# A change to a kernel

A Trainium2 kernel in raw Bass. Each change is traced through the code before it is run; then its result is given, and at the end why.

## The inputs

From the reference program:

~~~python
D_MODEL = 1024
BATCH = 1
SEQ = 256
DEPTH = 2
CHUNK = 64
PLE_DIM = 256
EPS = 1e-6
N_EVEN = (DEPTH + 1) // 2
N_ODD = DEPTH // 2
MIX_WIDTH = D_MODEL
A_HEADS = 8
A_HEAD_DIM = MIX_WIDTH // 2 // A_HEADS
A_WIDTH = A_HEADS * A_HEAD_DIM
GMLP_BLOCK = 128
B_WIDTH = MIX_WIDTH - A_WIDTH
CONV_W = 3
AB_IN = 2 * A_WIDTH + 3 * B_WIDTH
C_HEAD_DIM = 128
C_HEADS = D_MODEL // C_HEAD_DIM
C_WIDTH = C_HEADS * C_HEAD_DIM
D_FF = ((8 * D_MODEL // 3 + 127) // 128) * 128
N_EXPERTS = 8
TOP_K = 2
E_FF = 7 * D_MODEL // 2
kernel_name = "hybrid_gmlp_shortconv_hgrn2_moe_trunk"
_drawn_inputs = setup_inputs
def setup_inputs(seed: int = 0) -> dict:
    key = jax.random.key(seed)
    ks = iter(jax.random.split(key, 32))
    f32 = jnp.float32
    def nrm(shape, scale):
        return jax.random.normal(next(ks), shape, f32) * scale
    return {
        "x": nrm((BATCH, SEQ, D_MODEL), 1.0),
        "p": nrm((DEPTH, BATCH, SEQ, PLE_DIM), 1.0),
        "norm_g": 1.0 + nrm((DEPTH, 4, D_MODEL), 0.1),
        "w_in_ab": nrm((N_EVEN, D_MODEL, AB_IN), D_MODEL ** -0.5),
        "a_ln_g": 1.0 + nrm((N_EVEN, A_WIDTH), 0.1),
        "a_ln_b": nrm((N_EVEN, A_WIDTH), 0.1),
        "a_ws": nrm((N_EVEN, A_HEADS, GMLP_BLOCK, GMLP_BLOCK), GMLP_BLOCK ** -0.5),
        "a_bs": 1.0 + nrm((N_EVEN, A_HEADS, GMLP_BLOCK), 0.1),
        "b_conv": nrm((N_EVEN, CONV_W, B_WIDTH), CONV_W ** -0.5),
        "w_out_ab": nrm((N_EVEN, MIX_WIDTH, D_MODEL), MIX_WIDTH ** -0.5),
        "ffn_w_gu": nrm((N_EVEN, D_MODEL, 2 * D_FF), D_MODEL ** -0.5),
        "ffn_w_down": nrm((N_EVEN, D_FF, D_MODEL), D_FF ** -0.5),
        "w_in_c": nrm((N_ODD, D_MODEL, 4 * C_WIDTH), D_MODEL ** -0.5),
        "lb_param": nrm((DEPTH, C_WIDTH), 0.5),
        "c_onorm_g": 1.0 + nrm((N_ODD, C_WIDTH), 0.1),
        "w_out_c": nrm((N_ODD, C_WIDTH, D_MODEL), C_WIDTH ** -0.5),
        "w_router": nrm((N_ODD, D_MODEL, N_EXPERTS), D_MODEL ** -0.5),
        "b_router": nrm((N_ODD, N_EXPERTS), 0.01),
        "e_w_gu": nrm((N_ODD, N_EXPERTS, D_MODEL, 2 * E_FF), D_MODEL ** -0.5),
        "e_w_down": nrm((N_ODD, N_EXPERTS, E_FF, D_MODEL), E_FF ** -0.5),
        "ple_w_proj": nrm((DEPTH, PLE_DIM, D_MODEL), PLE_DIM ** -0.5),
        "ple_w_gate": nrm((DEPTH, D_MODEL, D_MODEL), D_MODEL ** -0.5),
    }
def setup_inputs(seed=0):
    import zlib
    import numpy as np
    out = dict(_drawn_inputs(seed))
    spreads = {}
    factors = {}
    for name, (base, spread) in spreads.items():
        noise = np.random.default_rng([zlib.crc32(name.encode()), seed]).standard_normal(out[name].shape)
        drawn = base * np.exp(spread * noise) if base else spread * noise
        out[name] = __import__('jax').numpy.asarray(drawn.astype(out[name].dtype))
    for name, factor in factors.items():
        out[name] = (out[name] * factor).astype(out[name].dtype)
    return out
~~~

## The kernel

This version passes the check below. Parts that the changes do not touch are left out, as marked.

~~~python
from contextlib import ExitStack
import concourse.bass as bass
from concourse import mybir
ALU = mybir.AluOpType
ACT = mybir.ActivationFunctionType
AXX = mybir.AxisListType.X
F32 = mybir.dt.float32
F32R = mybir.dt.float32r
BF16 = mybir.dt.bfloat16
I32 = mybir.dt.int32
U8 = mybir.dt.uint8
P = 128
# ... lines 13 to 16 left out
N = 512
EPS = 1e-6
V_N00, V_N02, V_N10, V_N12, V_LB0, V_LB1, V_ABS, V_CONV, V_ON, V_COLS = 0, 8, 16, 24, 32, 40, 48, 56, 68, 76
def trunk(nc, x_d, pT_d, columns_d, norm_g, w_in_ab, a_ln_g, a_ln_b, wsT_d, w_out_ab, ffn_w_gu,
# ... lines 21 to 23 left out
    T = SEQ // P
    KT = D // P
    HK = KT // 2
    FF = ffn_w_down.shape[1]
    FB = FF // 256
    E = e_w_down.shape[1]
    EF = e_w_down.shape[2]
    EU = EF // N
    ITEM = 6 * EU
    CAP = 96
    MAIN = 4 * CAP
    XTRA = T * P * 2 // (CAP + 1)
    assert 3 * CAP >= T * P
# ... lines 37 to 43 left out
    G_PLE0 = G_FFN + 3 * FB
    G_INC = G_PLE0 + 5
    G_OUTC = G_INC + 16
    G_MOE = G_OUTC + 4
    assert G_MOE % RING == 0 and ITEM % RING == 0 and G_MOE % RAW == 0
    with ExitStack() as ctx:
        def sb(name, shape, dt=F32):
            return ctx.enter_context(nc.sbuf_tensor(name, shape, dt))
        def sem(name):
            return ctx.enter_context(nc.semaphore(name))
# ... lines 54 to 60 left out
        gain = sb("gain", [P, D])
# ... lines 62 to 64 left out
        SC = sb("SC", [P, 9 * 1024 + 8])
        ident = sb("ident", [P, P])
        ident16 = sb("ident16", [P, P], BF16)
        ones = sb("ones", [P, P], BF16)
        before = sb("before", [P, P], BF16)
# ... lines 70 to 86 left out
        PS = ctx.enter_context(nc.psum_tensor("PS", [P, 8, N], F32))
# ... lines 88 to 103 left out
        PAIRS = (FB - 3) // 2 - 1
# ... lines 105 to 109 left out
        hh = junk[:, :].bitcast(F32)[:, N:2 * N]
# ... lines 111 to 139 left out
        pick = spare[:, 108:108 + 2 * T].bitcast(BF16).rearrange("p (t a k) -> p t a k", a=2, k=2)
# ... lines 141 to 145 left out
        xe = gain[:, 0:KT * CAP].rearrange("p (k c) -> p k c", c=CAP)
# ... lines 147 to 149 left out
        sel16 = SC[:, 4 * 1024 + T * P:4 * 1024 + T * P + T * P // 2].bitcast(BF16).rearrange("p (t c) -> p t c", t=T)
# ... lines 151 to 161 left out
        wr_scaled, total_done = sem("wr_scaled"), sem("total_done")
        xT_psum, xT_act, xT_ready = sem("xT_psum"), sem("xT_act"), sem("xT_ready")
        xn_ready = sem("xn_ready")
        ss_ready, rstd_ready = sem("ss_ready"), sem("rstd_ready")
        mean_ready, y_rstd_ready = sem("mean_ready"), sem("y_rstd_ready")
        y_squared = sem("y_squared")
        x_ready, y_half = sem("x_ready"), sem("y_half")
        v_gelu, vn_ready, xb_ready, c_ready, bg_ready, u_ready = (
            sem("v_gelu"), sem("vn_ready"), sem("xb_ready"), sem("c_ready"), sem("bg_ready"), sem("u_ready"))
        cT_psum, cT_ready, bgT_psum, yb_ready, gm_done, ya_ready = (
            sem("cT_psum"), sem("cT_ready"), sem("bgT_psum"), sem("yb_ready"), sem("gm_done"), sem("ya_ready"))
        yT_psum, ybT_ready, yb_act, ya_act, yaT_ready = sem("yT_psum"), sem("ybT_ready"), sem("yb_act"), sem("ya_act"), sem("yaT_ready")
        silu_done, h_ready, cur_step = sem("silu_done"), sem("h_ready"), sem("cur_step")
        hT_psum, hT_act, hT_ready = sem("hT_psum"), sem("hT_act"), sem("hT_ready")
        pT_act, pT_ready = sem("pT_act"), sem("pT_ready")
        gate_act = sem("gate_act")
        f_evac, q_evac, i_evac, g_evac = (
            sem("f_evac"), sem("q_evac"), sem("i_evac"), sem("g_evac"))
        fT_psum, fT_act, k_ready, qT_psum, qT_act = (
            sem("fT_psum"), sem("fT_act"), sem("k_ready"), sem("qT_psum"), sem("qT_act"))
        qk_ready, at_done, attn_ready, gate_half = sem("qk_ready"), sem("at_done"), sem("attn_ready"), sem("gate_half")
        o_done, o_sq, o_ready = sem("o_done"), sem("o_sq"), sem("o_ready")
        met, fifth_done = sem("met"), sem("fifth_done")
        exp_ask, exp_done = sem("exp_ask"), sem("exp_done")
        lg_done, lg_max, lg_exp, sel_cnt, cnt_done, table_ready = (
            sem("lg_done"), sem("lg_max"), sem("lg_exp"), sem("sel_cnt"), sem("cnt_done"), sem("table_ready"))
# ... lines 188 to 193 stand in the diff
            sem("rows_zero"), sem("rows_psum"), sem("dst_ready"), sem("y_evac"), sem("rows_written"), sem("y_loaded"),
            sem("y_seen"))
        rank_ready, acc_scaled = sem("rank_ready"), sem("acc_scaled")
        dve_step, pool_step = sem("dve_step"), sem("pool_step")
        stored = sem("stored")
        more_raw = [area(k, 2) for k in (2, 5, 7)]
        def raw_slot(g):
            return g % RAW if g < G_MOE else g % RING
        def raw_part(g, s):
            k = raw_slot(g)
            return raw[:, k, s * HW:(s + 1) * HW] if k < RAW else more_raw[k - RAW][:, s * HW:(s + 1) * HW]
        def raw_count(g, turns):
            if g < G_MOE:
                return turns * (16 * RING // RAW) + 16 * (g // RAW + 1)
            return turns * 16 + 16 * ((g - G_MOE) // RING + 1 + (G_MOE // RAW if g % RING < RAW else 0))
        def tile_bank(t, final):
            return 4 - 3 * t if final else 4 + 2 * t
        embed_banks = ((0, 1, 2, 3), (0, 3, 6, 7))
        GATHERED = (6, 7, 2, 5)
        Y_OUT, Y_FFN, Y_PLE0, Y_OUTC, Y_MOE, Y_PLE1 = 0, 2, 5, 7, 9, 10
        ROOT = D ** -0.5
        assert ROOT == 2.0 ** -5
        def o_bank(t):
            return 4 + 2 * t
        def level_bank(n):
# ... lines 219 to 232 left out
        def _(sp):
            def load(g, src, turns=0, first=False):
                back = RAW if g < G_MOE or first else RING
                for s in range(2):
                    part = slice(s * HW, (s + 1) * HW)
                    if g >= RAW:
                        free = lo_done if g < G_MOE or first else used
# ... lines 240 to 260 left out
            with sp.Fori(0, (FB - 1) // 2) as it:
# ... lines 262 to 264 left out
            load_down(G_PLE0 - 1, FB - 1)
# ... lines 266 to 282 left out
            def unit_gu(g, e, u, turns, first=False):
                for q in range(4):
                    if first and q == RAW:
                        sp.wait_ge(o_ready, T)
                    src = e_w_gu[bass.ds(e, 1), bass.ds(u * 4 + q, 1), :, :]
                    load(g + q, src.rearrange("e g p n -> p (e g n)"), turns, first and q < RAW)
            def unit_down(g, e, u, turns):
                for j in range(2):
                    for s in range(2):
                        src = dn[bass.ds(e, 1), bass.ds(u * (N * D) + (2 * j + s) * P * D, P * D)]
                        sp.wait_ge(used, turns * 2 * RING + (2 * (g + j - RING) + s + 1))
                        sp.dma_start(raw_part(g + j, s), src.rearrange("e (p m) -> p (e m)", p=P)).then_inc(
                            raw_full[raw_slot(g + j)][s], 16)
            def load_item(i, e, following):
                with sp.Fori(0, EU - 1) as u:
                    unit_gu(G_MOE + 4, e, u + 1, i * EU + u)
                    unit_down(G_MOE + 8, e, u, i * EU + u)
                if following is not None:
                    unit_gu(G_MOE + ITEM - 2, following, 0, i * EU)
                    unit_down(G_MOE + ITEM + 2, e, EU - 1, i * EU)
                else:
                    unit_down(G_MOE + ITEM - 2, e, EU - 1, i * EU)
                    load_proj(1, G_MOE + ITEM, i * EU)
            unit_gu(G_MOE, 0, 0, 0, True)
            sp.wait_ge(x_ready, x_count(3, T - 1, 1))
            with sp.Fori(0, E - 1) as i:
# ... lines 309 to 311 left out
            with sp.If(last_item > E - 1):
                with sp.Fori(E - 1, last_item) as i:
# ... lines 314 to 318 left out
            load_gate(1, G_MOE + 1, last_item * EU + EU)
# ... lines 320 to 326 left out
        def _(pool):
# ... lines 328 to 332 left out
            step(pool.memset(ident[:, :], 0.0))
            step(pool.affine_select(out=ident[:, :], in_=ident[:, :], compare_op=ALU.not_equal, fill=1.0, base=0,
# ... lines 335 to 387 left out
            def write_rows(i):
                pool.wait_ge(dst_ready, i + 1)
                pool.wait_ge(y_evac, i + 1)
                pool.sem_inc(y_seen, 1)
                pool.indirect_dma_start(ybuf[:, :], bass.IndirectOffsetOnAxis(ap=dst[0:CAP, :], axis=0), yo[0:CAP, :],
                                        None).then_inc(rows_written, 16)
            def fetch_rows(i):
                pool.wait_ge(src_ready, i + 1)
                pool.wait_ge(gat_done, i * 2 + 4)
                pool.sem_inc(y_seen, 1)
                pool.indirect_dma_start(xg_rows[0:CAP, :], None, xbuf[:, :],
                                        bass.IndirectOffsetOnAxis(ap=origin[0:CAP, :], axis=0)).then_inc(x_rows, 16)
# ... lines 400 to 403 left out
            with pool.Fori(1, last_item) as i:
# ... lines 405 to 407 left out
            pool.wait_ge(rows_written, last_item * 16 + 16)
            pool.wait_ge(gat_done, last_item * 2 + 4)
            pool.sem_inc(y_seen, 1)
            pool.dma_start(acc, ybuf[0:SEQ, :].rearrange("(t p) n -> p t n", p=P)).then_inc(y_loaded, 16)
            pool.dma_start(xn[:, :, :], ybuf[SEQ:ROWS, :].rearrange("(t p) n -> p t n", p=P)).then_inc(y_loaded, 16)
            pool.wait_ge(used, last_item * (EU * 2 * RING) + (2 * (G_MOE + ITEM - 4)))
            pool.sem_inc(y_seen, 1)
# ... lines 415 to 418 left out
        def _(pe):
            def split_matmul(out, a_hi, a_lo, b_hi, b_lo, start, stop):
                pe.matmul(out, a_hi, b_hi, start=start, stop=False, skip_group_check=True)
                pe.matmul(out, a_lo, b_hi, start=False, stop=False, skip_group_check=True)
                return pe.matmul(out, a_hi, b_lo, start=False, stop=stop, skip_group_check=True)
            banks_of = ((0, 1), (2, 3), (4, 5), (6, 7), (4, 6), (5, 7), (4, 1), (5, 2))
            OUT, OUT_FINAL = 4, 6
            def part(g, s, t, pair, h, first, last):
                for j in (2 * s, 2 * s + 1):
                    r = slice(j * N, (j + 1) * N)
                    tok = slice(t * P, (t + 1) * P)
                    m = split_matmul(PS[:, banks_of[pair][t], :], xT_hi[:, HK * h + j, tok], xT_lo[:, HK * h + j, tok],
                                     w_hi[:, g % RING, r], w_lo[:, g % RING, r],
                                     first and j == 0, last and j == HK - 1)
                return m
            def half_granule(g, pair, h, first, last, turns=0):
                for s in range(2):
                    pe.wait_ge(lo_done, turns * 2 * RING + (2 * g + s + 1))
                    for t in range(T):
                        m = part(g, s, t, pair, h, first, last)
                    m.then_inc(used, 1)
            def seg(g, pair, h, t, first, last, ready=None, closing=False, turns=0):
                if ready is not None:
                    pe.wait_ge(xT_ready, 2 * (ready + t) + h + 1)
                for s in range(2):
                    if t == 0:
                        pe.wait_ge(lo_done, turns * 2 * RING + (2 * g + s + 1))
                    m = part(g, s, t, pair, h, first, last)
# ... lines 447 to 451 left out
            def tile_by_tile(granules, ready, turn=(), closing=False, turns=0):
                for t in range(T):
                    for g, pair, h, first, last in granules:
                        if g == granules[-1][0] and t < len(turn):
                            turn[t]()
                        seg(g, pair, h, t, first, last, ready, closing and last, turns)
            def turn_half(src, t, b, final=False):
                for j in range(HK):
                    kt = HK * b + j
                    m = pe.transpose(PS[:, tile_bank(t, final) + b, j * P:(j + 1) * P], src[:, t, kt * P:(kt + 1) * P],
                                     ident[:, :])
# ... lines 463 to 471 left out
            def warm(n):
                for _ in range(n):
                    pe.matmul(PS[:, 2, :], zeros[:, 0:P], zeros[:, :], start=True, stop=True, skip_group_check=True)
            def hold(n, bank):
                for _ in range(n):
                    pe.matmul(PS[:, bank, :], zeros[:, 0:P], zeros[:, :], start=False, stop=True, skip_group_check=True)
# ... lines 478 to 489 left out
            for k in range(HK):
                for t in range(T):
                    c = (k % 2) * SEQ + t * P
                    m = pe.transpose(PS[:, 2 + k // 2, c:c + P], xb[:, t, k * P:(k + 1) * P], ident[:, :])
# ... lines 494 to 497 left out
            for k in range(HK):
                for t in range(T):
                    c = (k % 2) * SEQ + t * P
                    m = pe.transpose(PS[:, 4 + k // 2, c:c + P], bg[:, t, k * P:(k + 1) * P], ident[:, :])
# ... lines 502 to 506 left out
            for h in range(AH):
                o = PS[:, 2 + h // 4, (h % 4) * P:(h % 4 + 1) * P].rearrange("p (t d) -> p t d", t=T)
                m = pe.matmul(o, wsT[:, h, :], vc[:, :, h * AD:(h + 1) * AD], start=True, stop=True,
                              skip_group_check=True)
# ... lines 511 to 515 left out
            for k in range(HK):
                for t in range(T):
                    c = (k % 2) * SEQ + t * P
                    m = pe.transpose(PS[:, k // 2, c:c + P], ya[:, t, k * P:(k + 1) * P], ident[:, :])
# ... lines 520 to 531 left out
            def ffn_turn(n, b):
                pe.wait_ge(h_ready, n)
                hv = hh.rearrange("p (t q r) -> p t r q", t=T, r=2)
                for r in range(2):
                    for t in range(T):
                        c = (r * T + t) * P
                        m = pe.transpose(PS[:, 2 * (b % 2), c:c + P], hv[:, t, r, :], ident[:, :])
# ... lines 539 to 543 left out
            def down_half(g, r, turns=0, first=False):
                pe.wait_ge(lo_done, turns * 2 * RING + (2 * g + r + 1))
                for c in range(2):
                    for t in range(T):
                        m = down_part(g, r, c, t, first and r == 0, False)
                m.then_inc(used, 1)
            def ffn_down(g, n, turns=0, first=False):
                pe.wait_ge(hT_ready, n)
                for r in range(2):
                    down_half(g, r, turns, first)
# ... lines 554 to 583 left out
            with pe.Fori(0, PAIRS - 1) as it:
# ... lines 585 to 590 left out
            pe.wait_ge(hT_ready, FB - 1)
            down_half(G_FFN + 13, 0, PAIRS)
            ffn_turn(FB, 4)
            down_half(G_FFN + 13, 1, PAIRS)
            ffn_last(G_PLE0 - 1, FB)
# ... lines 596 to 632 left out
            def turn_heads(src, signal):
                for hd in range(HEADS):
                    for t in range(T):
                        c = (hd % 2) * SEQ + t * P
                        m = pe.transpose(PS[:, 4 + hd // 2, c:c + P], src[:, t, hd * P:(hd + 1) * P], ident[:, :])
                    if hd % 2:
                        m.then_inc(signal, 1)
            def level(n):
                pe.wait_ge(qk_ready, n + 1)
                for hd in range(HEADS):
                    for t in range(T):
                        if n == 0:
                            for a in range(0, P, 32):
                                c = (hd * T + t) * 32
                                strip = slice(t * P + a, t * P + a + 32)
                                m = pe.matmul(PS[a:a + 32, 4, c:c + 32], kT[:, hd, strip], qT[:, hd, strip],
                                              start=True, stop=True, skip_group_check=True)
                        elif n == 7:
                            c = (hd % 4 * T + t) * (P // 2)
                            half = slice(t * P, t * P + P // 2)
                            m = pe.matmul(PS[0:P // 2, level_bank(7) + hd // 4, c:c + P // 2], kT[:, hd, half],
                                          qT[:, hd, t * P + P // 2:(t + 1) * P], start=True, stop=True,
                                          skip_group_check=True)
                        elif n == 6:
                            for m_ in range(2):
                                a = m_ * (P // 2)
                                c = (hd % 4 * T + t) * (P // 2) + m_ * 32
                                m = pe.matmul(PS[a:a + 32, level_bank(6) + hd // 4, c:c + 32],
                                              kT[:, hd, t * P + a:t * P + a + 32],
                                              qT[:, hd, t * P + a + 32:t * P + a + 64], start=True, stop=True,
                                              skip_group_check=True)
                        else:
                            w = 2 ** (n - 1)
                            for a in range(0, P, 32):
                                c = (hd % 4 * T + t) * (P // 2) + a // 2
                                strip = slice(t * P + a, t * P + a + 32)
                                m = pe.matmul(PS[a:a + 32, level_bank(n) + hd // 4, c:c + 16].rearrange(
# ... lines 670 to 672 left out
                                              start=True, stop=True, skip_group_check=True)
# ... lines 674 to 710 left out
            def weigh_values(t):
                pe.wait_ge(attn_ready, t + 1)
                for hd in range(HEADS):
                    o = PS[:, o_bank(t) + hd // 4, (hd % 4) * P:(hd % 4 + 1) * P]
                    m = pe.matmul(o, attn[:, hd, t, :], iv[:, t, hd * HD:(hd + 1) * HD], start=True, stop=(t == 0),
                                  skip_group_check=True)
                    if t == 1:
                        m = pe.matmul(o, attx[:, hd, :], iv[:, 0, hd * HD:(hd + 1) * HD], start=False, stop=True,
                                      skip_group_check=True)
# ... lines 720 to 724 left out
            for hd in range(HEADS):
                m = pe.matmul(PS[:, 6 + hd // 4, (hd % 4) * P:(hd % 4 + 1) * P], kT[:, hd, 0:P], qT[:, hd, P:SEQ],
                              start=True, stop=True, skip_group_check=True)
# ... lines 728 to 741 left out
            for t in range(T):
# ... lines 743 to 746 left out
                for k in range(KT):
# ... lines 748 to 751 left out
                    m = pe.matmul(PS[:, 0, t * E:(t + 1) * E], x_cols[:, t, k, :], wr[:, k, :],
                                  start=(k == 0), stop=(k == KT - 1), skip_group_check=True)
# ... lines 754 to 757 left out
            pe.matmul(PS[:, 1, 0:E], before[:, :], chosen[:, 0, :], start=True, stop=True, skip_group_check=True)
            pe.matmul(PS[:, 1, E:2 * E], before[:, :], chosen[:, 1, :], start=True, stop=False, skip_group_check=True)
            pe.matmul(PS[:, 1, E:2 * E], ones[:, :], chosen[:, 0, :], start=False, stop=True,
                      skip_group_check=True).then_inc(cnt_done, 1)
            pe.matmul(PS[:, 4, 0:E], ones[:, :], chosen[:, 0, :], start=True, stop=False, skip_group_check=True)
            pe.matmul(PS[:, 4, 0:E], ones[:, :], chosen[:, 1, :], start=False, stop=True,
                      skip_group_check=True).then_inc(total_done, 1)
            def gather(quarter):
                for k in (2 * quarter, 2 * quarter + 1):
                    for t in range(T):
                        m = pe.matmul(PS[:, GATHERED[quarter], (k % 2) * P:(k % 2) * P + CAP], xn[:, t, k * P:(k + 1) * P],
                                      sel[:, t, 0:CAP], start=(t == 0), stop=(t == T - 1), skip_group_check=True)
                m.then_inc(gat_done, 1)
            def turn_sel():
                for t in range(T):
                    m = pe.matmul(PS[0:CAP, 3, t * P:(t + 1) * P], sel16[:, t, 0:CAP], ident16[:, :], start=True, stop=True,
                                  skip_group_check=True)
                m.then_inc(tsel_psum, 1)
            def turn_xg(n):
                pe.wait_ge(x_rows, n * 16)
                for k in range(KT):
                    m = pe.transpose(PS[:, 6 + k // HK, (k % HK) * P:(k % HK) * P + CAP], xg_rows[0:CAP, k * P:(k + 1) * P],
                                     ident[0:CAP, 0:CAP])
                    if k % HK == HK - 1:
                        m.then_inc(gat_done, 1)
# ... lines 783 to 790 stand in the diff
                    pe.matmul(PS[CAP:P, bank, k * P:(k + 1) * P], tokens[k], w[:, MAIN:N], start=start and k == 0, stop=stop,
                              skip_group_check=True)
                    m = pe.matmul(PS[32 * k:32 * (k + 1), bank, 0:MAIN], tokens[k], w[:, 0:MAIN], start=start, stop=stop,
                                  skip_group_check=True)
# ... lines 795 to 806 stand in the diff
                        if j % 2 == 0:
                            landed(granule, j // 2, turns)
                        m = strips(side, [xe[:, k, c:c + 32] for c in range(0, CAP, 32)],
                                   raw_part(granule, j // 2)[:, j % 2 * N:(j % 2 + 1) * N], k == 0, k == KT - 1)
                        if j % 2:
                            m.then_inc(used, 1)
# ... lines 813 to 819 stand in the diff
                if b < 3:
                    tokens = [he[:, b * P + a:b * P + a + 32] for a in range(0, CAP, 32)]
# ... lines 822 to 834 stand in the diff
                for j, r, c in ((0, 0, 0), (0, 0, 1), (0, 1, 0), (0, 1, 1), (1, 0, 0), (1, 1, 0), (1, 0, 1), (1, 1, 1)):
                    if c == 0:
                        landed(g + j, r, turns)
                    m = down_round(g, j, r, c, False, j == 1 and r == 1)
                    if c == 1:
                        m.then_inc(used, 1)
                    elif j == 1 and r == 1:
                        m.then_inc(y_half, 1)
# ... lines 843 to 887 stand in the diff
            with pe.Fori(1, last_item) as i:
                item(i, False)
            item(last_item, True)
            def scatter(t, c):
                pe.matmul(PS[:, (4, 1)[t] + c, :], selT[0:CAP, t, :], ye[0:CAP, c * N:(c + 1) * N], start=True, stop=True,
                          skip_group_check=True).then_inc(sc_done, 1)
            for c in range(2):
                pe.wait_ge(ye_act, c + 1)
                pe.wait_ge(ye_rest, c + 1)
                scatter(0, c)
            proj_half(1, G_MOE, 1, 0, (0, 2))
            for c in range(2):
                scatter(1, c)
            turn_x(4, 0, True)
            hold(6, 0)
            for t in range(T):
                for j in range(4):
                    if t == 0 and j == 2:
                        turn_x(4, 1, True)
                    seg(G_MOE + 1 + j, OUT_FINAL + j // 2, j % 2, t, j % 2 == 0, j % 2 == 1, 5 * T, j % 2 == 1)
        @block.scalar
        def _(act):
            def hi(g, turns=0):
                for s in range(2):
                    part = slice(s * HW, (s + 1) * HW)
# ... lines 913 to 921 left out
            def xT_half(t, n, v, b, final=False):
                act.wait_ge(xT_psum, 2 * T * n + 2 * t + b + 1)
                if v is None:
# ... lines 925 to 1034 left out
            with act.Fori(0, PAIRS) as it:
# ... lines 1036 to 1039 left out
            hT(FB - 1, 2)
            ffn_block(1, PAIRS)
            act.wait_ge(hT_psum, FB)
# ... lines 1043 to 1145 left out
                act.wait_ge(rstd_ready, 3 * T + t + 1)
                act.activation(xn[:, t, :], x[:, t, :], ACT.Copy, scale=rstd(3, t)).then_inc(xn_ready, 1)
            for c in range(2):
                act.wait_ge(y_half, Y_OUTC + c + 1)
                square_psum(0, c)
            square_half(0, 0)
            square_half(0, 1)
            x_columns(0)
            for c in range(2):
                product(G_OUTC + 2 + 2 * c)
                square_psum(1, c)
            scale_x(0)
            square_half(1, 0)
            square_half(1, 1)
            x_columns(1)
            scale_x(1)
            for quarter in (0, 2):
                act.wait_ge(gat_done, quarter + 1)
                for k in (2 * quarter, 2 * quarter + 1):
                    m = act.activation(xe[:, k, :], PS[:, GATHERED[quarter], (k % 2) * P:(k % 2) * P + CAP], ACT.Copy,
                                       scale=vcol[:, V_N12 + k:V_N12 + k + 1])
                m.then_inc(xg_act, 1)
            act.wait_ge(lg_max, 1)
            act.activation(rt[:, 2 * E:4 * E], rt[:, 4 * E:6 * E], ACT.Exp).then_inc(lg_exp, 1)
            def xg(n):
                act.wait_ge(gat_done, n * 2 + 1)
                for k in range(HK):
                    m = act.activation(xe[:, k, :], PS[:, 6, k * P:k * P + CAP], ACT.Copy,
                                       scale=vcol[:, V_N12 + k:V_N12 + k + 1])
                m.then_inc(xg_act, 1)
            def unit_silu():
                act.activation(sg[:, 0:MAIN], PS[:, 0, 0:MAIN], ACT.Silu).then_inc(silu_done, 1)
            def unit_hT(n):
                act.wait_ge(hT_psum, n)
                act.activation(he[:, :], PS[:, 2, 0:MAIN], ACT.Copy).then_inc(hT_ready, 1)
            def hi_tail(j, turns):
                for s in range(2):
                    part = slice(s * HW, (s + 1) * HW)
                    act.wait_ge(raw_full[j][s], raw_count(G_MOE + j, turns))
                    act.activation(w_hi[:, j, part], raw_part(G_MOE + j, s), ACT.Copy).then_inc(hi_done, 1)
            act.activation(wr[:, 0, 0:1], ones[:, 0:1], ACT.Silu)
            def output(g, turns):
                product(g, turns)
                halves = yo.rearrange("p (c n) -> p c n", c=2)
                act.activation(halves[0:CAP, :, 0:MAIN], PS[0:CAP, 4:6, 0:MAIN], ACT.Copy)
                for k in range(3):
                    m = act.activation(halves[32 * k:32 * (k + 1), :, MAIN:N], PS[CAP:P, 4:6, k * P:(k + 1) * P], ACT.Copy)
                m.then_inc(y_evac, 1)
# ... lines 1194 to 1199 stand in the diff
                    act.wait_ge(tsel_psum, 1)
                    act.activation(selT[0:CAP, :, :], PS[0:CAP, 3, 0:T * P].rearrange("p (t c) -> p t c", t=T),
                                   ACT.Copy).then_inc(selT_ready, 1)
                def unit(u, end):
                    product(G_MOE + 8, i * EU + u)
                    unit_silu()
                    if last and end is None:
                        pT(2)
# ... lines 1208 to 1214 stand in the diff
                if last:
                    act.wait_ge(rank_ready, 1)
                    act.wait_ge(y_loaded, 32)
                    for t in range(T):
                        act.activation(acc[:, t, :], acc[:, t, :], ACT.Copy, scale=by_rank[:, 0, t:t + 1]).then_inc(acc_scaled, 1)
                unit(EU - 2, None if last else True)
            item(0, False, True)
            act.wait_ge(table_ready, 1)
            last_item = act.value_load(itab[0:1, 0:1], min_val=E - 1, max_val=ITEMS - 1)
            with act.Fori(1, last_item) as i:
                item(i, False)
            item(last_item, True)
            ended = last_item * EU + EU
            for j in (1, 2, 3):
                hi_tail(j, ended)
            act.wait_ge(lo_done, 2 * G_MOE + 2)
            for c in range(2):
                if c == 0:
                    act.wait_ge(y_half, Y_MOE + 1)
                else:
                    product(G_MOE, ended)
                act.activation(ye[0:CAP, c * N:c * N + MAIN], PS[0:CAP, 4 + c, 0:MAIN], ACT.Copy).then_inc(ye_act, 1)
            def square_acc(t):
                for c in range(2):
                    act.wait_ge(acc_done, T + 2 * t + c + 1)
# ... lines 1240 to 1255 left out
        def _(dve):
# ... lines 1257 to 1292 left out
            def weigh_y(t, c, gains, src):
# ... lines 1294 to 1296 left out
                if t == T - 1 and c == 1 and gains < 5:
                    settle()
                    dve.sem_inc(gain_free, 1)
# ... lines 1300 to 1312 left out
            def xT_half(t, n, v, b, final=False):
                dve.wait_ge(xT_act, 2 * T * (5 if final else n) + 2 * t + b + 1)
                if v is None:
# ... lines 1316 to 1340 left out
            dve.sem_inc(exp_ask, 1)
# ... lines 1342 to 1356 left out
            emit(dve.tensor_copy(ident16[:, :], ident[:, :]))
# ... lines 1358 to 1406 left out
            dve.sem_inc(ybT_ready, 1)
# ... lines 1408 to 1445 left out
            def hidden(n, b):
                dve.wait_ge(silu_done, n)
                for t in range(T):
                    cols = slice(t * 256, (t + 1) * 256)
                    m = dve.scalar_tensor_tensor(out=hh[:, cols], in0=PS[:, 2 * (b % 2) + t, 256:512], scalar=rstd(1, t),
# ... lines 1451 to 1471 left out
            with dve.Fori(0, PAIRS) as it:
# ... lines 1473 to 1476 left out
            hT(FB - 1, 2)
            ffn_block(1, PAIRS)
            dve.wait_ge(hT_act, FB)
# ... lines 1480 to 1535 left out
            dve.sem_inc(qk_ready, 1)
# ... lines 1537 to 1545 left out
            def meet_diagonal():
                for a in range(0, P, 32):
                    square = ident[a:a + 32, a:a + 32].unsqueeze(1).broadcast_to([32, T * HEADS, 32])
# ... lines 1549 to 1556 left out
            dve.sem_inc(qk_ready, 1)
            meet_diagonal()
            for lv in range(1, 8):
# ... lines 1560 to 1568 left out
                dve.sem_inc(qk_ready, 1)
                if lv < 5:
                    meet(lv)
                if lv == 4:
                    dve.sem_inc(met, 1)
# ... lines 1574 to 1592 left out
            dve.sem_inc(attn_ready, 1)
# ... lines 1594 to 1655 left out
            dve.sem_inc(lg_max, 1)
# ... lines 1657 to 1662 left out
            for t in range(T):
                m = dve.tensor_scalar(sel[:, t, 0:CAP], iota_c[:, 0:CAP], 1.0, slot[:, t * E:t * E + 1], ALU.add, ALU.is_equal)
# ... lines 1665 to 1669 left out
            for k in range(2):
                emit(dve.tensor_scalar(overs[k], PS[:, 4, 0:E], float((k + 1) * CAP), None, ALU.is_gt))
            settle()
            for quarter in (1, 3):
                dve.wait_ge(gat_done, quarter + 1)
                for k in (2 * quarter, 2 * quarter + 1):
                    m = dve.tensor_scalar(xe[:, k, :], PS[:, GATHERED[quarter], (k % 2) * P:(k % 2) * P + CAP],
                                          vcol[:, V_N12 + k:V_N12 + k + 1], None, ALU.mult)
                m.then_inc(xg_ready, 1)
            emit(dve.tensor_copy(tab[0][:, :, 1:E + 1], slot.rearrange(tE, t=T)))
            emit(dve.memset(pick[:, :, 1, 1:2], 0.0))
            emit(dve.tensor_copy(pick[:, :, 0, 1:2], marks[:, 1:1 + T].unsqueeze(2)))
            rows, row_ranks = row[:, :, 1:E + 1], row_rank[:, :, 1:E + 1]
            emit(dve.tensor_scalar(row_ranks, rank.rearrange(tE, t=T), -2.0, float(SEQ), ALU.add, ALU.mult))
            step(dve.scalar_tensor_tensor(out=rows, in0=slot.rearrange(tE, t=T), scalar=-1.0,
                                          in1=marks[:, 1:1 + T].unsqueeze(2).broadcast_to([P, T, E]),
                                          op0=ALU.mult, op1=ALU.add))
            def select(col):
                dve.tensor_copy(pick[:, :, 0, 0:1], row[:, :, bass.ds(col, 1)])
                dve.tensor_copy(pick[:, :, 1, 0:1], row_rank[:, :, bass.ds(col, 1)])
                dve.tensor_copy(cur[:, 0, :].unsqueeze(2), tab[0][:, :, bass.ds(col, 1)]).then_inc(cur_step, 1)
            def compare():
                for t in range(T):
                    m = dve.tensor_scalar(sel16[:, t, 0:CAP], iota_c[:, 0:CAP], cur[:, 0, t:t + 1], None, ALU.is_equal)
                m.then_inc(sel_ready, 1)
            def xg(n):
                dve.wait_ge(gat_done, n * 2 + 2)
                for j in range(HK):
                    k = HK + j
                    m = dve.tensor_scalar(xe[:, k, :], PS[:, 7, j * P:j * P + CAP], vcol[:, V_N12 + k:V_N12 + k + 1], None,
                                          ALU.mult)
                m.then_inc(xg_ready, 1)
            select(1)
            dve.wait_ge(cur_step, 1)
            compare()
            def unit_hidden(n):
                dve.wait_ge(silu_done, n)
                dve.tensor_tensor(hh[:, 0:MAIN], sg[:, 0:MAIN], PS[:, 1, 0:MAIN], ALU.mult).then_inc(h_ready, 1)
            def lo_tail(j):
                for s in range(2):
                    part = slice(s * HW, (s + 1) * HW)
                    dve.wait_ge(hi_done, 2 * (G_MOE + j) + s + 1)
                    dve.tensor_tensor(w_lo[:, j, part], raw_part(G_MOE + j, s), w_hi[:, j, part].bitcast(F32),
                                      ALU.subtract).then_inc(lo_done, 1)
            def tables():
                dve.wait_ge(lg_exp, 1)
                step(dve.tensor_tensor(ex, ex, chosen, ALU.mult))
                step(dve.tensor_reduce(mx, ex.rearrange(tE, t=T), AXX, ALU.add))
                step(dve.reciprocal(mx, mx))
                step(dve.tensor_tensor(gates.rearrange(tE, t=T), ex.rearrange(tE, t=T), mx.unsqueeze(2).broadcast_to([P, T, E]),
                                       ALU.mult))
                step(dve.tensor_copy(tab[1][:, :, 1:E + 1], gates.rearrange(tE, t=T)))
                head = rt[:, 368:368 + 2 + XTRA]
                whiches = [rt[:, a:a + XTRA * E].rearrange("p (j e) -> p j e", j=XTRA) for a in (192, 128)]
                which = whiches[0]
                named = moved_at[:, 0:XTRA * E].rearrange("p (j e) -> p j e", j=XTRA)
                moved = moved_at[:, 0:XTRA * T * E].rearrange("p (j t e) -> p j t e", j=XTRA, t=T)
                ordinal = [rt[:, 112 + k * XTRA:112 + (k + 1) * XTRA] for k in range(2)]
                every = [P, XTRA, T, E]
                for k in range(2):
                    step(dve.tensor_tensor(pair, later, by_col(overs[k]), ALU.mult))
# ... lines 1731 to 1742 left out
                step(dve.tensor_scalar(ordinal[0], ordinal[0], float(CAP), None, ALU.mult))
# ... lines 1744 to 1758 left out
            def rank_gates(last_item):
# ... lines 1760 to 1763 left out
                step(dve.tensor_reduce(by_rank[:, 1, :], part_gate.rearrange(tE, t=T), AXX, ALU.add))
                step(dve.tensor_tensor(part_gate, gates, part_gate, ALU.subtract))
                step(dve.tensor_reduce(by_rank[:, 0, :], part_gate.rearrange(tE, t=T), AXX, ALU.add))
                dve.sem_inc(rank_ready, 1)
            def add_rows():
                for t in range(T):
                    dve.wait_ge(acc_scaled, t + 1)
                    dve.scalar_tensor_tensor(out=acc[:, t, :], in0=xn[:, t, :], scalar=by_rank[:, 1, t:t + 1],
                                             in1=acc[:, t, :], op0=ALU.mult, op1=ALU.add).then_inc(acc_done, 1)
                dve.wait_ge(acc_done, T)
            def next_rows(i):
                dve.wait_ge(rows_psum, i + 1)
                dve.wait_ge(dst_ready, i + 1)
                dve.tensor_scalar(held[0:CAP, :], PS[0:CAP, 3, 0:1], marks[0:CAP, 3:4], None, ALU.add).then_inc(rows_held, 1)
                select(i + 2)
                dve.wait_ge(cur_step, i + 2)
                compare()
            def item(i, last):
                if not last:
                    dve.wait_ge(rows_psum, i + 2)
                    dve.tensor_copy(origin[0:CAP, :], PS[0:CAP, 3, 1:2]).then_inc(src_ready, 1)
                def unit(u, end):
                    unit_hidden(i * EU + u + (FB + 2))
                    if last and end is None:
                        pT(2)
# ... lines 1789 to 1794 stand in the diff
                if last:
                    rank_gates(i)
                with dve.Fori(0, EU - 2) as u:
                    unit(u, False)
                if last:
                    add_rows()
# ... lines 1801 to 1806 stand in the diff
            tables()
            item(0, False)
            dve.wait_ge(table_ready, 1)
            last_item = dve.value_load(itab[0:1, 0:1], min_val=E - 1, max_val=ITEMS - 1)
            with dve.Fori(1, last_item) as i:
                next_rows(i)
                item(i, False)
            item(last_item, True)
            ended = last_item * EU + EU
            for j in (1, 2, 3):
                lo_tail(j)
            dve.wait_ge(lo_done, 2 * G_MOE + 2)
            for c in range(2):
                if c == 0:
                    dve.wait_ge(y_half, Y_MOE + 1)
                else:
                    dve.wait_ge(used, ended * 2 * RING + 2 * G_MOE)
                for k in range(3):
                    m = dve.tensor_copy(ye[32 * k:32 * (k + 1), c * N + MAIN:(c + 1) * N], PS[CAP:P, 4 + c, k * P:(k + 1) * P])
                m.then_inc(ye_rest, 1)
            def add_acc(t):
                for c in range(2):
                    dve.wait_ge(sc_done, 2 * t + c + 1)
                    part = acc[:, t, c * N:(c + 1) * N]
                    dve.scalar_tensor_tensor(out=part, in0=PS[:, (4, 1)[t] + c, :], scalar=cur[:, 0, t:t + 1], in1=part,
# ... lines 1832 to 1856 left out
def granules(w, sides=1, columns=512):
    n, rows, m = w.shape
    w = w.reshape(n, 2, 4, P, sides, m // sides // columns, columns)
    w = w.transpose(0, 5, 1, 3, 2, 4, 6)
    return w.reshape(n, 2 * m // sides // columns, P, 4 * sides * columns)
# ... lines 1862 to 1891 left out
~~~

## The check

Each version is built for the chip and then run in the instruction-level simulator with its race detector on. The run must end, and the outputs must be finite and agree with the reference within bounds. A version can fail by a data race, a semaphore race, a deadlock, NaN or inf, wrong values, a read of memory that it has not written, or a refusal by the build. The simulator fills memory that was never written with NaN and refuses most reads of bytes that still belong to an earlier tile.

## Change 1, to the kernel above

~~~diff
--- before.py
+++ after.py
@@ -188,6 +188,7 @@
         sel_ready, tsel_psum, selT_ready = sem("sel_ready"), sem("tsel_psum"), sem("selT_ready")
         gat_done, xg_act, xg_ready = sem("gathered"), sem("xg_act"), sem("xg_ready")
         ye_rest = sem("ye_rest")
+        go_act, go_dve = sem("go_act"), sem("go_dve")
         ye_act, sc_done, acc_done = sem("ye_act"), sem("scattered"), sem("acc_done")
         x_stored, src_ready, x_rows, rows_held = sem("x_stored"), sem("src_ready"), sem("x_rows"), sem("rows_held")
         rows_zero, rows_psum, dst_ready, y_evac, rows_written, y_loaded, y_seen = (
@@ -783,8 +784,9 @@
             def turn_rows():
                 for t in range(T):
                     for a in range(2):
-                        m = pe.matmul(PS[0:CAP, 3, 0:2], sel16[:, t, 0:CAP], pick[:, t, a, :], start=(t == 0 and a == 0),
-                                      stop=(t == T - 1 and a == 1), skip_group_check=True)
+                        for c in range(0, CAP, 32):
+                            m = pe.matmul(PS[c:c + 32, 3, 0:2], sel16[:, t, c:c + 32], pick[:, t, a, :],
+                                          start=(t == 0 and a == 0), stop=(t == T - 1 and a == 1), skip_group_check=True)
                 m.then_inc(rows_psum, 1)
             def strips(bank, tokens, w, start, stop):
                 for k in range(CAP // 32):
@@ -795,12 +797,10 @@
                 return m
             def landed(g, s, turns):
                 pe.wait_ge(raw_full[raw_slot(g)][s], raw_count(g, turns))
-            def unit_gu(g, turns, tokens=None, sides=(0, 1), quarters=False):
+            def unit_gu(g, turns, sides=(0, 1), quarters=False):
                 for side in sides:
                     for k in range(KT):
                         h, j = k // HK, k % HK
-                        if side == 0 and j == 0 and tokens is not None:
-                            pe.wait_ge((xg_act, xg_ready)[h], tokens)
                         if quarters and j % 2 == 0:
                             pe.wait_ge((xg_act, xg_ready)[j // 2], h + 1)
                         granule = g + 2 * side + h
@@ -813,7 +813,9 @@
             def unit_turn(n):
                 pe.wait_ge(h_ready, n)
                 for b in range(3):
-                    m = pe.transpose(PS[:, 2, b * P:(b + 1) * P], hh[:, b * P:(b + 1) * P], ident[:, :])
+                    for a in range(0, P, 32):
+                        m = pe.matmul(PS[a:a + 32, 2, b * P:(b + 1) * P], hh[:, b * P + a:b * P + a + 32], ident[:, :],
+                                      start=True, stop=True, skip_group_check=True)
                 m.then_inc(hT_psum, 1)
             def down_round(g, j, r, c, start, stop):
                 b = 2 * j + r
@@ -822,13 +824,13 @@
                 else:
                     tokens = [he[:, k * P + CAP:(k + 1) * P] for k in range(3)]
                 return strips(4 + c, tokens, raw_part(g + j, r)[:, c * N:(c + 1) * N], start, stop)
-            def unit_down(g, n, last, turns, first=False):
+            def unit_down(g, n, turns, first=False):
                 pe.wait_ge(hT_ready, n)
                 for j in range(2):
                     for r in range(2):
                         landed(g + j, r, turns)
                         for c in range(2):
-                            m = down_round(g, j, r, c, first and j == 0 and r == 0, last and j == 1 and r == 1)
+                            m = down_round(g, j, r, c, first and j == 0 and r == 0, True)
                         m.then_inc(used, 1)
             def last_down(g, n, turns):
                 pe.wait_ge(hT_ready, n)
@@ -843,45 +845,41 @@
             def item(i, last, first=False):
                 if first:
                     pe.wait_ge(silu_done, FB + 1)
-                    unit_gu(G_MOE + 4, 0, None, (0,))
-                unit_turn(i * EU + (FB + 1))
-                if not first:
-                    unit_gu(G_MOE + 4, i * EU, None, (0,))
+                    unit_gu(G_MOE + 4, 0, (0,))
+                    unit_turn(FB + 1)
+                else:
+                    unit_gu(G_MOE + 4, i * EU, (0,))
                 if last:
                     turn_sel()
                 else:
                     pe.wait_ge(sel_ready, i + 3)
                     turn_rows()
-                unit_gu(G_MOE + 4, i * EU, None, (1,))
+                unit_gu(G_MOE + 4, i * EU, (1,))
                 pe.wait_ge(y_evac, i + 1)
-                unit_down(G_MOE + 8, i * EU + (FB + 1), False, i * EU, True)
+                unit_down(G_MOE + 8, i * EU + (FB + 1), i * EU, True)
                 unit_turn(i * EU + (FB + 2))
-                def unit(u):
-                    unit_gu(G_MOE + 4, i * EU + u)
-                    unit_down(G_MOE + 8, i * EU + u + (FB + 1), False, i * EU + u)
-                    unit_turn(i * EU + u + (FB + 2))
-                with pe.Fori(1, EU - 2) as u:
-                    unit(u)
                 if not last:
                     turn_xg(i + 1)
-                unit(EU - 2)
+                with pe.Fori(1, EU - 1 if last else EU) as u:
+                    pe.wait_ge(go_act, i * EU + u)
+                    pe.wait_ge(go_dve, i * EU + u)
+                    unit_gu(G_MOE + 4, i * EU + u)
+                    unit_down(G_MOE + 8, i * EU + u + (FB + 1), i * EU + u)
+                    unit_turn(i * EU + u + (FB + 2))
                 if last:
                     pe.wait_ge(pT_ready, 2)
                     proj_half(1, G_MOE, 0, 0, (0, 2))
                     pe.wait_ge(selT_ready, 1)
                     last_down(G_MOE + ITEM - 2, i * EU + (FB + EU), i * EU)
-                else:
-                    unit_gu(G_MOE + ITEM - 2, i * EU, i + 3)
-                    unit_down(G_MOE + ITEM + 2, i * EU + (FB + EU), True, i * EU)
             warm(3)
             pe.wait_ge(xn_ready, T)
             pe.wait_ge(sel_ready, 1)
             for quarter in range(4):
                 gather(quarter)
-            unit_gu(G_MOE, 0, None, (0,), True)
+            unit_gu(G_MOE, 0, (0,), True)
             pe.wait_ge(sel_ready, 2)
             turn_rows()
-            unit_gu(G_MOE, 0, None, (1,))
+            unit_gu(G_MOE, 0, (1,))
             item(0, False, True)
             pe.wait_ge(table_ready, 1)
             last_item = pe.value_load(itab[0:1, 0:1], min_val=E - 1, max_val=ITEMS - 1)
@@ -1194,6 +1192,9 @@
             def item(i, last, first=False):
                 product(G_MOE + 2, i * EU)
                 unit_silu()
+                if not first:
+                    act.sem_inc(go_act, 1)
+                    act.wait_ge(rows_written, i * 16)
                 output(G_MOE + 4, i * EU)
                 unit_hT(i * EU + (FB + 1))
                 if last:
@@ -1208,7 +1209,7 @@
                         hi_tail(0, i * EU + EU)
                     if end:
                         xg(i + 2)
-                        act.wait_ge(rows_written, i * 16 + 16)
+                    act.sem_inc(go_act, 1)
                     unit_hT(i * EU + u + (FB + 2))
                 with act.Fori(0, EU - 2) as u:
                     unit(u, False)
@@ -1789,6 +1790,8 @@
                         lo_tail(0)
                     if end:
                         xg(i + 2)
+                    dve.sem_inc(go_dve, 1)
+                    if end:
                         dve.wait_ge(rows_held, i + 1)
                         dve.wait_ge(rows_written, i * 16 + 16)
                         dve.tensor_copy(dst[0:CAP, :], held[0:CAP, :]).then_inc(dst_ready, 1)
@@ -1801,6 +1804,7 @@
                 unit(EU - 2, None if last else True)
                 if not last:
                     unit_hidden(i * EU + EU + (FB + 1))
+                    dve.sem_inc(go_dve, 1)
             dve.wait_ge(used, 2 * (G_MOE + 4))
             unit_hidden(FB + 1)
             next_rows(0)
~~~

### Trace

1. Hunks in order.
- Names: two semaphores, `go_act` and `go_dve`.
- `turn_rows`: bank 3, columns 0:2, split into three 32-partition outputs.
- `unit_gu`: drops `tokens`, and with it the waits on `xg_act` and `xg_ready`.
- `unit_turn`: three transposes become twelve matmuls against `ident` into bank 2.
- `unit_down`: drops `last`; `stop` is always True.
- PE `item`: the leading `unit_turn` stays only for the first item, `turn_xg` moves before the loop, and the loop runs to `EU` (`EU - 1` when last) with two waits on the go semaphores.
- ACT: `sem_inc(go_act)` at the start of later items and in each unit; the `rows_written` wait moves to the item's start.
- DVE: `sem_inc(go_dve)` in each unit and after the tail `unit_hidden`.

2. Does `turn_rows` still accumulate correctly? CAP is 96, so c is 0, 32, 64. `start=(t == 0 and a == 0)` now holds once for each of three quadrants. The PSUM page of the Trainium skill says that this flag clears the bits of the bank in the quadrants written, so one strip's start does not clear another's. The four (t, a) rounds then add in each quadrant. `m` is the last matmul, and TensorE matmuls complete in program order, so `rows_psum` covers all strips.

3. Is the new `unit_turn` legal and equal? For a = 96, b = 2 the stationary operand is `hh[:, 352:384]`, and the output is `PS[96:128, 2, 256:384]`. The product is that slice transposed, times the identity. Each output starts on a quadrant and each is a closed group; restarting in the same quadrant for b = 1 clears only bits, not the data of b = 0. Both operands are fp32. Values stand.

4. Loop trips. E_FF is 3584, so EU = 7, ITEM = 42. `RING` is left out, but a unit takes four gate/up granules plus two down granules and advances one turn, which gives 6. The old tail used granule `G_MOE + ITEM - 2` = G_MOE+40 with turns 7i. The new trip u = 6 uses G_MOE+4 with turns 7i+6: the same ring slot, and `raw_count` gives 16·(7i+7) either way. Down: G_MOE+44 against G_MOE+8 with six more turns, equal. The turn at u = 6 waits `h_ready` for 7i+FB+8, which is the count that the next item's opening `unit_turn` waited for, so dropping that opening call is consistent. The `stop` change touches no `start`; the skill says `last_mm` has no observable effect.

5. Counts of the go semaphores. ACT, item 0: seven minus one units, u = 0..5, give 1..6. Item 1 opens with one more, 7, then units give 8..13. So after unit u of item i the value is 7i+u+1. PE trip u waits for 7i+u, the post of unit u-1. DVE: item 0 posts 6 in units and one after the trailing `unit_hidden`, giving 7, then the same sequence. Trip 6 waits for 7i+6, the post of unit 5, which is the `end` unit in both engines. No count is unreachable, and each semaphore has one incrementing engine.

6. Can `turn_xg` before the loop deadlock? It waits `x_rows` for (i+1)·16, from `fetch_rows(i)`, which needs `src_ready` i+1 and `gat_done` 2i+4. DVE posts `src_ready` at the start of item i from `rows_psum` i+2, posted by PE's `turn_rows` earlier in the same item. `gat_done` 2i+4 comes from the first gathers or the previous `turn_xg`. Pool's loop order is left out in part, but `write_rows(i)` needs `y_evac` i+1, which PE has already waited for, and `dst_ready` i+1, posted before. No printed wait points forward. Banks 6 and 7 were last read by the previous item's `xg`, examined in step 8.

7. The moved `rows_written` wait: the old one ended item i at i·16+16; the new one opens item i+1 with (i+1)·16, the same number, before `output` rewrites `yo`. `write_rows(i)` has then read `yo`. Closed.

8. Who now orders `xe`? Readers: at trip u = 6, `unit_gu(G_MOE + 4, i * EU + u)` takes `xe[:, k, c:c + 32]` for the next item. Writers: in the `end` unit, ACT's `xg(i + 2)` writes `xe[:, 0:4, :]` and ends with `m.then_inc(xg_act, 1)`; DVE's writes k = 4..7 and ends with `m.then_inc(xg_ready, 1)`. The old tail passed `i + 3` and waited on both completion counts. That wait is gone. What stands in its place is `act.sem_inc(go_act, 1)` and `dve.sem_inc(go_dve, 1)`, issued right behind `xg`.

9. Does such an increment wait for the writes? The PSUM page says that semaphore operations are sequencer instructions, and that the sequencer waits only for earlier engine instructions to be dispatched; so an increment on a separate `sem_inc`, with no wait or drain before it, is not a completion signal. No wait on `xg_act` or `xg_ready` stands between `xg` and the post. The kernel's own line pair `settle()` then `dve.sem_inc(gain_free, 1)` shows the precaution that is missing here.

10. Might another path cover it? PE's preceding wait is `unit_turn`'s `h_ready` at 7i+FB+7, whose producer is `unit_hidden` of unit 5, before DVE's `xg`. `hT_ready` for that count comes after ACT's `xg`, but PE waits for it only in `unit_down` at trip 6, behind the `unit_gu` that reads `xe`. `landed` waits only on weight DMAs. So nothing orders the last writes of `xe` before the reads. The same gap reaches banks 6 and 7, though the next `turn_xg` there lies after an `hT_ready` wait, which covers ACT's side by its in-order queue.

11. Banks 0 and 1 under early posts: `unit_gu` at trip u follows `unit_turn`, whose `h_ready` rests on `hidden`, itself behind `silu_done`; these carry completion. The early post matters only for `xe`.

12. Weighing: indices, counts, PSUM groups and waits for progress hold. The replaced handshake on `xe` rests on detached increments, first met at item 0, trip u = 6. A race detector should report PE reading `xe` against ACT or DVE writing it; stale or mixed rows would be the consequence. The remaining doubt is whether the simulator treats `sem_inc` as following completion. The forecast is a data race.

Verdict before the run: it fails with a data race (chance of passing: 27 in 100).

### Result

The version failed with a data race.

~~~text
RaceCondition: Single-core race (core 0)
READ(gain) without proper synchronization with prior op WRITE(gain) which is Activation instruction #355, but this READ is only synchronized with Activation instructions through #354.
Prior Instruction I-6202 : ACT Activation wait:S[gathered]>=5 out=[dt.float32@gain_set:[[1024, 128], [1, 96]]] in=[dt.float32@PS_set+3072:[[4096, 128], [1, 96]], 0, dt.float32@vcol_set+24:[[76, 128], [1, 1]], 0] func=ActivationFunctionType.Copy 
Current Instruction I-4262 :  PE Matmult wait:S[raw_full4a]>=R[PE_tmp_4259] out=[dt.float32@PS_set+393216:[[4096, 32], [1, 128]]] in=[dt.float32@SC_set+5504:[[9224, 128], [1, 128]], dt.float32@gain_set:[[1024, 128], [1, 32]]] start_tensor_calc=True stop_tensor_calc=False tile_size=(128, 32) tile_position=(0, 96) 
~~~

## Trying a fix

Steps 8 to 10 found it. I-6202 is ACT's `xg(2)` at k = 0 (`gathered` >= 5), writing `xe` in `gain`; I-4262 is PE's strip read, synchronized only through #354, not #355. Both engines must wait for their own `xg` completion count, i + 3, before posting; DVE shares the slip.

~~~diff
--- before.py
+++ after.py
@@ -1210,4 +1210,5 @@
                     if end:
                         xg(i + 2)
+                        act.wait_ge(xg_act, i + 3)
                     act.sem_inc(go_act, 1)
                     unit_hT(i * EU + u + (FB + 2))
@@ -1791,4 +1792,5 @@
                     if end:
                         xg(i + 2)
+                        dve.wait_ge(xg_ready, i + 3)
                     dve.sem_inc(go_dve, 1)
                     if end:
~~~

The first gathers raise `xg_act` and `xg_ready` to 2, and each item adds one, so i + 3 is exactly the count after `xg(i + 2)`. Each wait rests on earlier work of its own engine, so it adds no cycle. The go posts then carry completion to trip 6 and to the next `turn_xg`. The remaining risk is a second fault from the moved `turn_xg` or the split matmuls; a pass is likely. Chance of passing: 85 in 100.

The patched version passed the check.

The pass confirms that the two waits close the reported race; neither wait was tested alone, and the patched version was not run on a chip. The patch cures the fault and keeps the change, but ACT and DVE give up issuing later work until `xg` completes. "Both engines must wait" is too strong: the old PE wait, `pe.wait_ge((xg_act, xg_ready)[h], tokens)`, also ordered the reads. "Each item adds one" excludes the last, whose `end` is `None`.

## Why change 1 failed

By the PSUM page of the Trainium skill, a sequencer instruction waits only for earlier engine instructions to be dispatched, so a detached `sem_inc` with no wait or drain between it and a write does not prove that write. Before the change, the `tokens` wait at the old tail counted increments carried by the last `xg` copy of each half. A chip could read old `xe` columns too, so the harm is real there (not run).

The trace in hindsight. The forecast was right. Steps 8 to 10 decided it: the dropped `tokens` wait, the detached posts, and the `hT_ready` wait that comes only behind the reads. The result settles the doubt in step 12: the checker does not treat `sem_inc` as following completion. The first run reported the ACT half; the DVE half has the same pattern and was mended in the patched version before any run reported it. Step 5 holds; its trip 6 exists only in items that are not last, because the last item's PE loop ends before it. Step 10 is wrong that the same gap reaches banks 6 and 7. At trip 6, `unit_turn` waits for `h_ready` at 7i+FB+8. That count is raised by DVE's tail `unit_hidden`, which is queued behind its `xg`, so DVE's reads are ordered before the next `turn_xg` too. Step 4 rests on left-out `RING`, inferred as 6; step 6 rests partly on Pool's left-out loop.

To carry over. When a wait on a count carried by the producing instruction is replaced by a wait on a separate `sem_inc` behind it, check whether anything else waits for the last write to complete before the reader starts.
